# A change to a kernel

A Trainium2 kernel in raw Bass. Each change is traced through the code before it is run; then its result is given, and at the end why.

## The inputs

From the reference program:

~~~python
D_MODEL = 1024
BATCH = 1
SEQ = 512
DEPTH = 2
N_BRANCH = 4
BRANCH_WIDTH = D_MODEL // 2
POOL_WINDOWS = (2, 4, 8, 16)
POOL_GROUPS = len(POOL_WINDOWS)
POOL_GROUP_DIM = BRANCH_WIDTH // POOL_GROUPS
HGRN_HEAD_DIM = 128
HGRN_HEADS = BRANCH_WIDTH // HGRN_HEAD_DIM
HGRN_CHUNK = 64
GMLP_CHUNK = 128
GMLP_GROUPS = 4
GMLP_GROUP_DIM = BRANCH_WIDTH // GMLP_GROUPS
FOX_HEAD_DIM = 128
FOX_HEADS = BRANCH_WIDTH // FOX_HEAD_DIM
FOX_BLOCK = 128
N_IN = BRANCH_WIDTH * (1 + 4 + 2 + 3) + FOX_HEADS
PEER_HEADS = 8
PEER_N_KEYS = 128
PEER_N_EXPERTS = PEER_N_KEYS * PEER_N_KEYS
PEER_TOPK = 16
PEER_QUERY_DIM = 256
PEER_HALF = PEER_QUERY_DIM // 2
PEER_BLOCK = 128
ALPHA = (2.0 * DEPTH) ** 0.25
BETA = (8.0 * DEPTH) ** -0.25
LN_EPS = 1e-5
RMS_EPS = 1e-6
NEG_BIG = -1e30
kernel_name = "hybrid_pool_hgrn2_gmlp_fox_peer_deepnorm"
_drawn_inputs = setup_inputs
def setup_inputs(seed: int = 0) -> dict:
    key = jax.random.key(seed)
    ks = jax.random.split(key, 24)
    f32 = jnp.float32
    L, D, W = DEPTH, D_MODEL, BRANCH_WIDTH
    def nrm(k, shape, scale):
        return jax.random.normal(k, shape, f32) * scale
    return {
        "x": nrm(ks[0], (BATCH, SEQ, D), 1.0),
        "w_in": nrm(ks[1], (L, D, N_IN), D ** -0.5),
        "b_fox_f": nrm(ks[2], (L, FOX_HEADS), 0.1),
        "pool_w": nrm(ks[3], (L, POOL_GROUPS, POOL_GROUP_DIM, POOL_GROUP_DIM), POOL_GROUP_DIM ** -0.5),
        "pool_scale": 1.0 + nrm(ks[4], (L, W), 0.02),
        "hgrn_lb_logits": nrm(ks[5], (L, W), 0.1),
        "hgrn_norm_g": 1.0 + nrm(ks[6], (L, HGRN_HEAD_DIM), 0.02),
        "gmlp_ln_g": 1.0 + nrm(ks[7], (L, W), 0.02),
        "gmlp_ln_b": nrm(ks[8], (L, W), 0.02),
        "gmlp_ws": nrm(ks[9], (L, GMLP_GROUPS, GMLP_CHUNK, GMLP_CHUNK), 0.02),
        "gmlp_bs": 1.0 + nrm(ks[10], (L, GMLP_GROUPS, GMLP_CHUNK), 0.01),
        "w_gate": nrm(ks[11], (L, D, N_BRANCH * D), D ** -0.5),
        "b_gate": nrm(ks[12], (L, N_BRANCH * D), 0.02),
        "w_branch": nrm(ks[13], (L, N_BRANCH, W, D), BETA * W ** -0.5),
        "w_out": nrm(ks[14], (L, D, D), BETA * D ** -0.5),
        "ln1_g": 1.0 + nrm(ks[15], (L, D), 0.02),
        "ln1_b": nrm(ks[16], (L, D), 0.02),
        "peer_wq": nrm(ks[17], (L, D, PEER_HEADS * PEER_QUERY_DIM), D ** -0.5),
        "peer_keys": nrm(ks[18], (L, 2, PEER_HEADS, PEER_N_KEYS, PEER_HALF), PEER_HALF ** -0.5),
        "peer_u": nrm(ks[19], (L, PEER_N_EXPERTS, D), D ** -0.5),
        "peer_v": nrm(ks[20], (L, PEER_N_EXPERTS, D), BETA),
        "ln2_g": 1.0 + nrm(ks[21], (L, D), 0.02),
        "ln2_b": nrm(ks[22], (L, D), 0.02),
    }
def setup_inputs(seed=0):
    import zlib
    import numpy as np
    out = dict(_drawn_inputs(seed))
    spreads = {}
    factors = {'b_fox_f': 3.092,
     'pool_scale': 3.573,
     'hgrn_lb_logits': 8.0,
     'hgrn_norm_g': 4.133,
     'gmlp_ln_g': 29.332,
     'gmlp_ln_b': 29.96,
     'gmlp_bs': 14.59,
     'b_gate': 4.354}
    for name, (base, spread) in spreads.items():
        noise = np.random.default_rng([zlib.crc32(name.encode()), seed]).standard_normal(out[name].shape)
        drawn = base * np.exp(spread * noise) if base else spread * noise
        out[name] = __import__('jax').numpy.asarray(drawn.astype(out[name].dtype))
    for name, factor in factors.items():
        out[name] = (out[name] * factor).astype(out[name].dtype)
    return out
~~~

## The kernel

This version passes the check below. Parts that the changes do not touch are left out, as marked.

~~~python
import math
from contextlib import ExitStack
import concourse.bass as bass
from concourse import mybir
F32 = mybir.dt.float32
F32R = mybir.dt.float32r
U32 = mybir.dt.uint32
U16 = mybir.dt.uint16
ALU = mybir.AluOpType
ACT = mybir.ActivationFunctionType
AX = mybir.AxisListType.X
ds = bass.ds
P = 128
D_MODEL = 1024
SEQ = 512
DEPTH = 2
KT = D_MODEL // P
NT = SEQ // P
W = D_MODEL // 2
WT = W // P
# ... lines 21 to 31 left out
LEVELS = (64, 32, 16, 8)
# ... lines 33 to 37 left out
TD = SEQ - FAR
# ... lines 39 to 44 left out
NG_AHEAD = AHEAD_ROUTE + AHEAD_SPREAD
# ... lines 46 to 51 stand in the diff
FAR_PER_GROUP = FAR_DOTS + (13,) * 6 + (4,) * 11 + (3,) * 2 + (0,) * 2
WIDE = 4
N_CAND = WIDE * TOPK + (TOPK - WIDE) * WIDE
T_POOL, T_HQ, T_GU, T_FQ, T_HF, T_FK = range(6)
N_HI, N_HG, N_GV, N_FV = range(4)
W_IN_ORDER = (0, 1, 5, 7, 2, 8, 3, 4, 6, 9)
def make_link(eng, sem, start=0):
# ... lines 59 to 65 left out
def as_f32(v):
    return v.bitcast(F32)
def matmul_split(nc, out, lhsT, rhs, first, last):
    (lh, ll), (rh, rl) = lhsT, rhs
    nc.tensor.matmul(out, lh, rl, start=first, stop=False)
    nc.tensor.matmul(out, lh, rh, start=False, stop=False)
    return nc.tensor.matmul(out, ll, rh, start=False, stop=last)
def matmul_high(nc, out, high, rhs, first):
    rh, rl = rhs
    nc.tensor.matmul(out, high, rl, start=first, stop=False)
    nc.tensor.matmul(out, high, rh, start=False, stop=False)
def build_program(nc, a):
    with ExitStack() as whole:
# ... lines 79 to 90 left out
        sem = Signals()
        layers_seen = {}
        def sb(ctx, name, shape, dt=F32, side="left"):
            n = layers_seen[name] = layers_seen.get(name, -1) + 1
            return ctx.enter_context(nc.sbuf_tensor(f"{name}_{n}" if n else name, shape, dt, side=side))
        bank = [whole.enter_context(nc.psum_tensor(f"bank{i}", [P, 512], F32)) for i in range(8)]
        pool_rc = sb(whole, "pool_rc", [P, WT, 16])
        one_minus_lb = sb(whole, "one_minus_lb", [P, DEPTH, WT])
        head_sel = sb(whole, "head_sel", [P, WT])
        minus_rest = sb(whole, "minus_rest", [P, DEPTH, WT])
        sb(whole, "to_512", [P, 8])
        xh = sb(whole, "xT_high", [P, KT, SEQ], F32R)
        xl = sb(whole, "xT_low", [P, KT, SEQ], F32R)
        ident = sb(whole, "ident", [P, P])
        iota_row = sb(whole, "iota_row", [P, P])
        lvl_mask = sb(whole, "lvl_mask", [P, len(LEVELS) + 1, P])
        neg_mask = sb(whole, "neg_mask", [P, P], F32R)
        ident_r = sb(whole, "ident_r", [P, P], F32R)
# ... lines 109 to 178 left out
        x_far = sb(whole, "x_far", [P, D_MODEL], side="right")
# ... lines 180 to 184 left out
        class Norm:
# ... lines 186 to 226 left out
            def high(self, act, t):
                for half in range(2):
                    act.wait_ge(self.s["turned"], 2 * t + half + 1)
                    nc.scalar.activation(xh[:, 4 * half:4 * half + 4, t * P:(t + 1) * P],
                                         bank[2 * t + half][:].rearrange("p (q n) -> p q n", q=4), ACT.Copy).then_inc(self.s["high_done"], 1)
            def low(self, dve, t):
                for half in range(2):
                    part = (slice(None), slice(4 * half, 4 * half + 4), slice(t * P, (t + 1) * P))
                    dve.wait_ge(self.s["high_done"], 2 * t + half + 1)
                    nc.vector.tensor_tensor(xl[part], bank[2 * t + half][:].rearrange("p (q n) -> p q n", q=4), as_f32(xh[part]),
                                            ALU.subtract).then_inc(self.s["low_done"], 1)
# ... lines 238 to 244 stand in the diff
                raw = first_block[0].rearrange("p (r k n) -> p r k n", r=2, n=512)
                wh, wl = ([v.rearrange("p (k n) -> p k n", n=512), sb(ctx, name, [P, KT, 512], F32R)[:]]
                          for name, v in zip(("in_wh", "in_wl"), first_block[1:]))
# ... lines 248 to 250 left out
                early = projT[:].rearrange("p b q n -> p (b q n)")
                parts = [early[:, D_MODEL * i:D_MODEL * j] for i, j in ((0, 3), (3, 5), (5, 6), (6, 7))]
# ... lines 253 to 258 stand in the diff
                once = {n: sem(f"cn_{n}") for n in ("ident_done", "dve_chain", "pool_chain", "lb_in", "lb_shift", "lb_expd", "rc_seed")}
                def block_of(j, b):
                    return 2 * n_T + b if j == 0 else 2 * n_T + 2 + b
                with nc.Block() as block:
# ... lines 263 to 381 left out
                    def _(act):
# ... lines 383 to 386 left out
                        def high(j, b):
                            if isinstance(j, int) and j == 1:
                                act.wait_ge(mm_done, 7 + b)
                            elif not isinstance(j, int) or j:
                                act.wait_ge(mm_done, 8 * j + 4 * b - 4)
                            for r in range(2):
                                act.wait_ge(loaded[r], 32 * j + 16 * b + 16)
                                nc.scalar.activation(wh[b][:, 4 * r:4 * r + 4, :], raw[:, r], ACT.Copy).then_inc(w_high, 1)
# ... lines 395 to 407 left out
                        high(1, 1)
                        if layer == 0:
                            constants(nc, None, None, act, once, lbl, lb_work, lb_exp)
# ... lines 411 to 416 stand in the diff
                        def copy(o, i):
# ... lines 418 to 420 left out
                        def low(j, b):
                            for r in range(2):
                                dve.wait_ge(w_high, 4 * j + 2 * b + r + 1)
                                nc.vector.tensor_tensor(wl[b][:, 4 * r:4 * r + 4, :], raw[:, r], as_f32(wh[b][:, 4 * r:4 * r + 4, :]),
                                                        ALU.subtract).then_inc(w_low, 1)
# ... lines 426 to 439 left out
                        low(1, 1)
                        if layer == 0:
                            constants(nc, None, dve, None, once, lbl, lb_work, lb_exp)
# ... lines 443 to 448 stand in the diff
                    def _(pool):
# ... lines 450 to 454 left out
        def query_stage(layer, merged, early, keys, mixed, qT, load_next, raw, wo_in):
            with ExitStack() as ctx:
                wh = sb(ctx, "qs_wh", [P, KT * D_MODEL], F32R)
                wl = sb(ctx, "qs_wl", [P, KT * D_MODEL], F32R)
                wo_raw, wo_h, wo_l = (v[:].rearrange("p (k n) -> p k n", n=D_MODEL) for v in (raw, wh, wl))
# ... lines 460 to 465 left out
                loaded, w_high, w_low, mm_done, kept = (pj[n] for n in ("loaded", "w_high", "w_low", "mm_done", "kept"))
# ... lines 467 to 568 left out
                        def high(i, b):
                            if i:
                                act.wait_ge(mm_done, 4 * b + 4)
                            elif b:
                                act.wait_ge(s["sum_ready"], NT)
                            else:
                                act.wait_ge(wo_half, 2)
                            for r in range(2):
                                act.wait_ge(loaded[r], 32 * i + 16 * b + 16)
                                nc.scalar.activation(wq_h[:, b, 4 * r:4 * r + 4, :], wq_raw[:, r], ACT.Copy).then_inc(w_high, 1)
# ... lines 579 to 603 left out
                        def low(i, b, parts=range(2)):
                            for r in parts:
                                dve.wait_ge(w_high, 4 * i + 2 * b + r + 1)
                                nc.vector.tensor_tensor(wq_l[:, b, 4 * r:4 * r + 4, :], wq_raw[:, r], as_f32(wq_h[:, b, 4 * r:4 * r + 4, :]),
                                                        ALU.subtract).then_inc(w_low, 1)
# ... lines 609 to 638 left out
        peer = None
        kept = ExitStack()
        first_block = [sb(kept, "first_raw", [P, KT * 512], side="right")[:], sb(kept, "first_high", [P, KT * 512], F32R, side="right")[:],
                       sb(kept, "first_low", [P, KT * 512], F32R, side="right")[:]]
        for layer in range(DEPTH):
            with ExitStack() as upper:
                with ExitStack() as mix:
                    projT = sb(mix, "projT", [P, 6, 4, SEQ])
                    mixing = Signals()
                    with ExitStack() as ctx:
                        projN = sb(ctx, "projN", [P, 4, NT, W])
                        ffT = sb(ctx, "ffT", [WT, SEQ])
                        with ExitStack() as c2:
# ... lines 652 to 663 stand in the diff
                    ur = merged[:].rearrange("p k n -> p (k n)").rearrange("p (c k n) -> p c k n", c=EC, k=KT)
                    projecting = ExitStack()
                    w_raw = sb(projecting, "w_raw", [P, 4 * D_MODEL], side="right")
                    entered = [signal for name, signal in sem.named.items() if name[:3] in ("ln_", "pj_")]
                    def clear_entered(pool):
                        for signal in entered:
# ... lines 670 to 676 stand in the diff
                    def load(sp, r):
                        half = slice(EC // 2 * r, EC // 2 * (r + 1))
                        sp.dma_start(ur[:, half], a["peer_u"][layer, group, :, half]).then_inc(peer(f"{stage}_u_in{r}"), 16)
                    return load
                far = Far(nc, a, layer, sb, peer, upper, x_far)
                with ExitStack() as ffn:
# ... lines 683 to 685 left out
                    with ExitStack() as ctx:
# ... lines 687 to 691 left out
                        def load_next(sp):
# ... lines 693 to 702 left out
                    storing = spread_stage(nc, a, layer, sb, peer, bank, (xh, xl), u, first_u("ex", 0), iota_row, rowT, colT, gateT)
                first_block = [merged[:].rearrange("p k n -> p (k n)"), *(v[:].rearrange("p c k n -> p (c k n)") for v in (uh, ul))]
                def closing_norm(ctx):
                    return Norm(ctx, "cl", first_block[0][:, 0:DT * D_MODEL].rearrange("p (t d) -> p t d", d=D_MODEL), None,
# ... lines 707 to 727 stand in the diff
        gate_mm = sem("mg_gate_mm")
# ... lines 729 to 742 left out
                    body(KT * m + 2 * i + b, 2 * i + b, b)
# ... lines 744 to 754 stand in the diff
            return slice(KT if isinstance(n, int) and n < GATES_AHEAD else 0, KW)
        def round_of(n, b):
            if isinstance(n, int):
                return 16 * (n // 2) + 16 if n < GATES_AHEAD else 16 * (n // 2)
            return 8 * (n - b)
        with nc.Block() as block:
            @block.sync
            def _(sp):
# ... lines 763 to 781 left out
                for m in range(2, 4):
# ... lines 783 to 786 left out
                    with sp.Fori(2 if m == 2 else 0, KT // 2) as i:
                        for b in range(2):
                            n = KT * m + 2 * i + b
                            sp.wait_ge(w_low, n + 1)
# ... lines 791 to 795 left out
            def _(pe):
                pe.sem_inc(br_mm, 2)
                for m in range(4):
                    if m:
                        pe.wait_ge(br_low, branches_rounded(m))
# ... lines 801 to 814 stand in the diff
                            pe.wait_ge(w_high, n + 1)
# ... lines 816 to 818 left out
                            pe.wait_ge(w_low, n + 3)
# ... lines 820 to 822 left out
                        else:
                            pe.wait_ge(w_low, n + 3)
                        if not isinstance(n, int) or n > GATES_AHEAD:
                            pe.wait_ge(gated, n + 1)
                            for k in range(KT):
                                mm = matmul_split(nc, bank[b][:], (wh[:, b, k, :], wl[:, b, k, :]), (xh[:, k, :], xl[:, k, :]),
                                                  k == 0, k == KT - 1)
# ... lines 830 to 836 stand in the diff
            @block.scalar
            def _(act):
                act.sem_inc(gated, 2)
# ... lines 840 to 847 stand in the diff
                    if isinstance(n, int) and n in (GATES_AHEAD, GATES_AHEAD + 1):
                        act.wait_ge(full_in[b], 16)
# ... lines 850 to 858 stand in the diff
                        split_branch(m + 1)
                    def sigmoids(n, dt, b, last=False):
                        here = isinstance(n, int) and n < GATES_AHEAD
# ... lines 862 to 866 left out
                        nc.scalar.activation(gate[:, b, :], gate[:, b, :] if here else bank[b][:], ACT.Sigmoid, bias=b_gate[:, dt, m:m + 1] if isinstance(dt, int) else b_gate[:, ds(dt, 1), m]).then_inc(gated, 1)
# ... lines 868 to 880 left out
            def _(dve):
                V = nc.vector
                dve.sem_inc(w_low, 2)
                dve.sem_inc(prods, 2)
                dve.sem_inc(added, 2)
                def split_branch(m, k=None):
                    if m == 2:
# ... lines 888 to 907 stand in the diff
                    def products(n, dt, b, last=False):
# ... lines 909 to 911 left out
                        if m == 0:
                            V.tensor_tensor(merged[:, dt, :], gate[:, b, :], bank[2 + b][:], ALU.mult).then_inc(prods, 1)
                            V.engine_nop().then_inc(added, 1)
                        else:
                            V.tensor_tensor(prod[:, b, :], gate[:, b, :], bank[2 + b][:], ALU.mult).then_inc(prods, 1)
# ... lines 917 to 930 left out
class HiddenAhead:
    def __init__(self, nc, a, layer, ctx, sb, sem, bank, x, u, load_next, stage, first, groups, next_stage):
        self.nc, self.a, self.layer, self.bank, self.x, self.first = nc, a, layer, bank, x, first
        self.ur, self.uh, self.ul = u
        self.load_next, self.groups = load_next, groups
# ... lines 936 to 944 left out
    def load(self, sp, n, r):
        H = EC // 2
# ... lines 947 to 949 left out
    def store(self, sp, n, r):
        H = EC // 2
        sp.wait_ge(self.h_act, EC * n + H * r + H + 4)
        sp.dma_start(self.a["hidden"][self.first + n, :, H * r:H * r + H], self.hid[:, H * r:H * r + H]).then_inc(self.h_out[r], 16)
    def load_for_next_stage(self, sp, groups, r):
        H = EC // 2
# ... lines 956 to 969 left out
    def high(self, act, n, c):
        act.wait_ge(self.u_in[c // (EC // 2)], 16 * n + 16)
        act.wait_ge(self.h_mm, EC * n + c + 1)
        self.nc.scalar.activation(self.uh[:, c], self.ur[:, c], ACT.Copy).then_inc(self.u_high, 1)
    def low(self, eng, n, c):
        eng.wait_ge(self.u_high, EC * n + c + 1)
        eng.tensor_tensor(self.ul[:, c], self.ur[:, c], as_f32(self.uh[:, c]), ALU.subtract).then_inc(self.u_low, 1)
    def multiply(self, pe, n, c, part=slice(0, KT)):
        xh, xl = self.x
# ... lines 979 to 994 left out
        xh, xl = self.x
# ... lines 996 to 1011 left out
        self.gate = sb(ctx, "far_gate", [P, PAIRS])
# ... lines 1013 to 1035 left out
        V = self.nc.vector
# ... lines 1037 to 1046 left out
def route_stage(nc, a, layer, sb, sem, bank, qT, keys, x, u, load_next, ident, iota_row, rowT, colT, gateT, far):
    H, K = PEER_HEADS, TOPK
# ... lines 1049 to 1063 left out
        gate = sb(ctx, "pgate", [P, H, K])
# ... lines 1065 to 1148 left out
                def exponentials(t):
                    act.wait_ge(shifted, t + 1)
                    nc.scalar.activation(gate[:], gate[:], ACT.Exp).then_inc(expd, 1)
# ... lines 1152 to 1269 left out
        ahead = HiddenAhead(nc, a, layer, ctx, sb, sem, bank, x, u, load_next, "sp", AHEAD_ROUTE, AHEAD_SPREAD, "ex")
# ... lines 1271 to 1391 left out
def experts_stage(nc, a, layer, sb, sem, bank, xh, xl, u, far, storing, projected, closing_norm, first_block, pj):
    V, A = nc.vector, nc.scalar.activation
    H = EC // 2
    with ExitStack() as ctx:
        ur, uh, ul = u
        wh = sb(ctx, "w_high", [P, 2, EC, TD], F32R)
# ... lines 1398 to 1402 left out
        wl = sb(ctx, "w_low", [P, 2, EC, TD], F32R)
# ... lines 1404 to 1415 left out
        w_high = sem("ex_w_high")
        w_low = sem("ex_w_low")
# ... lines 1418 to 1423 left out
        norm = closing_norm(ctx)
# ... lines 1425 to 1435 left out
        with nc.Block() as block:
# ... lines 1437 to 1636 left out
            def _(dve):
# ... lines 1638 to 1710 left out
                else:
                    norm.low(dve, 0)
                    for r in range(2):
# ... lines 1714 to 1720 stand in the diff
    with ExitStack() as ctx:
        tmp = [sb(ctx, f"tmp{i}", [P, WT, SEQ]) for i in range(2)]
        gl_wh = sb(ctx, "gl_wh", [P, 2, KT, P], F32R)
        gl_wl = sb(ctx, "gl_wl", [P, 2, KT, P], F32R)
# ... lines 1725 to 1731 left out
        bs_row = sb(ctx, "bs_row", [P, WT, P])
# ... lines 1733 to 1743 stand in the diff
        rms = sb(ctx, "rms", [P, NT, WT])
# ... lines 1745 to 1762 left out
        o_mm, o_kept, ds_mm, s_upd, ss_ready, ss_sqrt, o_normed, o_turned = (
            sem(f"mx_{n}") for n in ("o_mm", "o_kept", "ds_mm", "s_upd", "ss_ready", "ss_sqrt", "o_normed", "o_turned"))
        fz_abs, fz_log, c_ready = (sem(f"mx_{n}") for n in ("fz_abs", "fz_log", "c_ready"))
        bias_mm, bias_added, att_zero = (sem(f"mx_{n}") for n in ("bias_mm", "bias_added", "att_zero"))
        fx_mm, fx_max, fx_exp, fx_p, fx_turned, fx_pt, fx_o, fx_kept = (
            sem(f"mx_{n}") for n in ("fx_mm", "fx_max", "fx_exp", "fx_p", "fx_turned", "fx_pt", "fx_o", "fx_kept"))
        gl_in = [sem(f"mx_gl_in{b}") for b in range(2)]
        gl_out = [sem(f"mx_gl_out{b}") for b in range(2)]
        gl_high, gl_low, gl_mm, gl_ready = (sem(f"mx_gl_{n}") for n in ("high", "low", "mm", "ready"))
        chain = sem("mx_chain")
        chain_a = sem("mx_chain_a")
        UNITS = WT * NT
        after = ([(("level", i), 2) for i in range(NL + 1)] + [(("keys", 0), 1)] + [(("tile", t), 1) for t in range(NT)]
                 + [(("norm", 0), 2)])
        first_step, at = {}, 0
        for part, count in after:
# ... lines 1779 to 1781 left out
        def fox_steps(step, part):
            for s in first_step[part]:
                step(s)
        def raw_gate(n):
            return gl_raw[:, n % 2] if 0 < n < GATES_EARLY else spare[:].rearrange("p (k n) -> p k n", n=P)
# ... lines 1787 to 1805 stand in the diff
                if n >= GATES_EARLY:
                    pe.wait_ge(gl_ready, n)
# ... lines 1808 to 1819 stand in the diff
                pe.wait_ge(gl_low, n + 1)
            for k_in in range(start, stop):
                mm = matmul_split(nc, bank_of_gate(n)[:], (gl_wh[:, n % 2, k_in, :], gl_wl[:, n % 2, k_in, :]),
                                  (x[0][:, k_in, :], x[1][:, k_in, :]), k_in == 0, k_in == KT - 1)
            if stop == KT:
                mm.then_inc(gl_mm, 1)
        def keep_gate(act, n):
            act.wait_ge(gl_mm, n + 1)
            if n >= 2:
                act.wait_ge(gl_out[n % 2], 16 * (n // 2))
            nc.scalar.activation(gl_kept[:, n % 2, :], bank_of_gate(n)[:], ACT.Copy).then_inc(gl_ready, 1)
            if n + 2 < GATES_AHEAD:
                high_gate(act, n + 2)
        with nc.Block() as block:
# ... lines 1834 to 1839 stand in the diff
                        ("lng", lng, a["gmlp_ln_g"][layer]),
                        ("lnb", lnb_row, a["gmlp_ln_b"][layer].partition_broadcast(P)),
                        ("ws", ws, a["gmlp_ws"][layer]), ("normg", norm_g, a["hgrn_norm_g"][layer])):
                    sp.dma_start(dst[:], src).then_inc(params_in[name], 16)
# ... lines 1844 to 1850 stand in the diff
                for b in range(2):
                    sp.dma_start(spare[:].rearrange("p (b k n) -> p b k n", b=2, n=P)[:, b],
                                 a["w_merge"][layer, 0, b, :, KT:]).then_inc(mg_loaded[b], 16)
                for n in range(GATES_AHEAD - 2, GATES_AHEAD):
                    sp.wait_ge(gl_ready, n + 1)
# ... lines 1856 to 1869 left out
            def _(pe):
# ... lines 1871 to 1897 left out
                def fox(s, between=()):
                    if s + 1 < UNITS:
                        logits(s + 1)
                    for n, start, stop in between:
                        multiply_gate(pe, n, start, stop)
                    if 0 <= s - 2 < UNITS:
                        turn(s - 2)
                    if 0 <= s - 3 < UNITS:
                        attend(s - 3)
# ... lines 1907 to 1950 left out
                for i in range(NL + 1):
# ... lines 1952 to 1954 left out
                    for t in range(NT):
                        at = NT * i + t
# ... lines 1957 to 1963 stand in the diff
                        mm.then_inc(lvl_mm, 1)
                    fox_and_gates(("level", i))
                pe.wait_ge(kd_x, 1)
                for t in range(NT):
                    at = NT * (NL + 1) + t
                    if t < 3:
                        pe.wait_ge(att_done, at - 2)
# ... lines 1971 to 1978 left out
                for t in range(NT):
# ... lines 1980 to 1996 left out
                    mm.then_inc(o_mm, 1)
# ... lines 1998 to 2017 stand in the diff
                        if s >= 3:
# ... lines 2019 to 2032 stand in the diff
                act.wait_ge(fones_done, 1)
                A(fz[0:WT, :], ffT[:], ACT.Abs, bias=b_fox[:, 0:1]).then_inc(fz_abs, 1)
# ... lines 2035 to 2088 left out
                for t in range(NT):
                    act.wait_ge(kd_turned, t + 1)
                    A(tmp[1][:, t, :], bank[(NT * (NL + 1) + t) % 3][:], ACT.Copy).then_inc(kd_kept, 1)
                fox(10)
                keep_gate(act, 12)
                for t in range(NT):
                    act.wait_ge(o_mm, t + 1)
                    A(tmp[0][:, t, :], bank[t % 2][:], ACT.Copy).then_inc(o_kept, 1)
# ... lines 2097 to 2114 stand in the diff
                def forget_of_head(h):
                    return V.tensor_scalar(forget_q[:, h % 2, :], fz[:], head_sel[:, h:h + 1], None, ALU.mult)
                def fox(s):
                    if s < UNITS:
                        cols = (s % NT + 1) * P
                        dve.wait_ge(fx_mm, s + 1)
                        V.tensor_reduce(fmax[:, s:s + 1], bank[4 + s % 2][:, 0:cols], AX, ALU.max, negate=True).then_inc(fx_max, 1)
                    n = s - 1
                    if 0 <= n < UNITS:
                        cols = (n % NT + 1) * P
                        dve.wait_ge(fx_exp, n + 1)
                        link(V.reciprocal(fsum[:, n:n + 1], fsum[:, n:n + 1]))
                        V.tensor_scalar(prob[:, n % 3, 0:cols], prob[:, n % 3, 0:cols], fsum[:, n:n + 1], None,
                                        ALU.mult).then_inc(fx_p, 1)
                    if s % NT == 0 and 0 < s // NT < WT - 1:
                        forget_of_head(s // NT + 1).then_inc(c_ready, 1)
                def blocks(v, r):
                    return v.rearrange("p h (n two r) -> p (h n) two r", two=2, r=r)
                def exponents(i):
# ... lines 2134 to 2140 left out
                    V.tensor_tensor(x[:, :, 1, :], b[:, :, 1, :], anchor, ALU.subtract).then_inc(lvl_d, 1)
                src = pin
                for i, w in enumerate(POOL_WINDOWS):
# ... lines 2144 to 2147 left out
                    V.tensor_tensor(pin[:, i, 0:16], prob[:, 0, 0:16], pin[:, i, 0:16], ALU.subtract)
                    V.scalar_tensor_tensor(out=pin[:, i, 16:], in0=dst[:, i, 16:], scalar=1.0 / w,
# ... lines 2150 to 2158 stand in the diff
                low_gate(dve, 2)
# ... lines 2160 to 2184 left out
                high_at, low_at = (slice(r, r + WT) for r in FORGET_ROWS[2:])
                rest = slice(FORGET_ROWS[1], FORGET_ROWS[1] + WT)
                V.tensor_scalar(forget_k[high_at, :], decayed, -1.0, None, ALU.mult)
# ... lines 2188 to 2199 stand in the diff
                for g in range(WT):
# ... lines 2201 to 2268 left out
                for t in range(NT - 1):
# ... lines 2270 to 2279 left out
                    ins.then_inc(s_upd, 1)
# ... lines 2281 to 2299 stand in the diff
def kernel(**inputs):
# ... lines 2301 to 2344 left out
~~~

## The check

Each version is built for the chip and then run in the instruction-level simulator with its race detector on. The run must end, and the outputs must be finite and agree with the reference within bounds. A version can fail by a data race, a semaphore race, a deadlock, NaN or inf, wrong values, a read of memory that it has not written, or a refusal by the build. The simulator fills memory that was never written with NaN and refuses most reads of bytes that still belong to an earlier tile. The race detector takes semaphore waits and drains, with what follows from them, as order. Queue order serves between TensorE's matmuls and transposes, except in the row-tile case below; on another engine it does not order a compute instruction's write after an earlier compute instruction's read, whatever the distance. It also counts as data races, when nothing orders them, two engines on one PSUM bank and 32-partition quadrant, reads included; two matmuls from different row tiles of one tiling mode into one bank and quadrant; and two Pool instructions in which different Q7 cores both read or both write the same 16 partitions, the cores being counted from each operand's start partition. A wait on an engine's compute instruction covers its earlier compute instructions. Most reads of SBUF or PSUM bytes last written under another tensor's name are refused, padding included.

## Change 1, to the kernel above

~~~diff
--- before.py
+++ after.py
@@ -46,6 +46,7 @@
 NG_FULL = NG - NG_AHEAD
 GATES_EARLY = 6
 GATES_AHEAD = 16
+GATE0_AT = (1408, 2432)
 N_EXPERTS = P * P
 RING = 5
 FAR_DOTS = (13,) * 8 + (12,) * 2
@@ -238,7 +239,7 @@
         def project_sems():
             return dict(loaded=[sem(f"pj_w_loaded{r}") for r in range(2)], w_high=sem("pj_w_high"), w_low=sem("pj_w_low"),
                         mm_done=sem("pj_mm_done"), kept=(sem("pj_kept_a"), sem("pj_kept_v")))
-        def enter_stage(layer, projT, projN, w_ff, ffT, peer_before, load_next, first_block):
+        def enter_stage(layer, projT, projN, w_ff, ffT, peer_before, load_next, first_block, gate0_raw, gate0, signals):
             n_T, n_N = 3, 2
             n_pairs = n_T + n_N
             with ExitStack() as ctx:
@@ -253,6 +254,7 @@
                 norm = Norm(ctx, "in", parts[0].rearrange("p (t d) -> p t d", d=D_MODEL),
                             parts[1].rearrange("p (t d) -> p t d", d=D_MODEL), parts[2], parts[3], rows_at=(1, 64))
                 s, pj = norm.s, project_sems()
+                gate0_in, gate0_high, gate0_low = signals
                 loaded, w_high, w_low, mm_done, kept = (pj[n] for n in ("loaded", "w_high", "w_low", "mm_done", "kept"))
                 small_in, small_h, small_l = sem("pj_small_in"), sem("pj_small_h"), sem("pj_small_l")
                 x_in = [sem(f"ln_in{t}") for t in range(NT)]
@@ -411,6 +413,9 @@
                         pairs_after_first(act, high, copy, scaled, 0)
                         act.wait_ge(small_in, 16)
                         nc.scalar.activation(sh[:], w_ff[:], ACT.Copy).then_inc(small_h, 1)
+                        act.wait_ge(mm_done, 8 * n_pairs - 4)
+                        act.wait_ge(gate0_in, 16)
+                        nc.scalar.activation(gate0[0], gate0_raw, ACT.Copy).then_inc(gate0_high, 1)
                     @block.vector
                     def _(dve):
                         link = make_link(dve, s["chain"])
@@ -443,6 +448,8 @@
                         pairs_after_first(dve, low, copy, scaled, 1)
                         dve.wait_ge(small_h, 1)
                         nc.vector.tensor_tensor(sl[:], w_ff[:], as_f32(sh[:]), ALU.subtract).then_inc(small_l, 1)
+                        dve.wait_ge(gate0_high, 1)
+                        nc.vector.tensor_tensor(gate0[1], gate0_raw, as_f32(gate0[0]), ALU.subtract).then_inc(gate0_low, 1)
                         dve.wait_ge(mm_done, 8 * n_pairs + 1)
                         nc.vector.tensor_copy(ffT[:], bank[0][0:WT, :])
                     @block.gpsimd
@@ -652,12 +659,16 @@
                             w_ff = sb(c2, "w_ff", [P, KT, WT], side="right")
                             def load_gate(sp):
                                 sp.dma_start(x_far[:].rearrange("p (k n) -> p k n", n=P), a["w_merge"][layer, 0, 0, :, 0:KT]).then_inc(mixing("mx_gl_in0"), 16)
-                            enter_stage(layer, projT, projN, w_ff, ffT, peer, load_gate, first_block)
+                            gate0_raw = x_far[:].rearrange("p (k n) -> p k n", n=P)
+                            gate0 = [first_block[1][:, at:at + KT * P].rearrange("p (k n) -> p k n", n=P)
+                                     for at in GATE0_AT]
+                            signals = [mixing(f"mx_gl_{n}") for n in ("in0", "high", "low")]
+                            enter_stage(layer, projT, projN, w_ff, ffT, peer, load_gate, first_block, gate0_raw, gate0, signals)
                         kept.close()
                         if peer:
                             peer.release()
-                        mg_loaded = [sem(f"mg_loaded{b}") for b in range(2)]
-                        mixer_stage(nc, a, layer, sb, mixing, mg_loaded, bank, (xh, xl), x_far, projT, projN, ffT, ident, ident_r, lvl_mask, neg_mask, head_sel,
+                        merging = ([sem(f"mg_loaded{b}") for b in range(2)], *(sem(f"mg_{n}") for n in ("w_high", "w_low", "br_high", "br_low")))
+                        first_w = mixer_stage(nc, a, layer, sb, mixing, merging, gate0, bank, (xh, xl), x_far, projT, projN, ffT, ident, ident_r, lvl_mask, neg_mask, head_sel,
                                     pool_rc, scan_keep, one_minus_lb, minus_rest, fmax, fsum)
                     kept = ExitStack()
                     merged = sb(kept, "merged", [P, KT, SEQ], side="right")
@@ -670,7 +681,7 @@
                             pool.sem_clear(signal)
                         mixing.clear(pool)
                     wo_in = [sem(f"wo_in{j}") for j in range(4)]
-                    merge_stage(nc, a, layer, sb, sem, bank, projT, xh, xl, x_far, merged, w_raw, wo_in, clear_entered)
+                    merge_stage(nc, a, layer, sb, sem, bank, projT, xh, xl, x_far, first_w, merged, w_raw, wo_in, clear_entered)
                     mixing.release()
                 peer = Signals()
                 def first_u(stage, group):
@@ -707,21 +718,23 @@
                                 far.rows[:, 0, :], far.rows[:, 1, :])
                 experts_stage(nc, a, layer, sb, peer, bank, xh, xl, u, far, storing, sem, closing_norm, first_block, project_sems())
         kept.close()
-def merge_stage(nc, a, layer, sb, sem, bank, projT, xh, xl, spare, merged, wo_raw, wo_in, clear_entered):
+def merge_stage(nc, a, layer, sb, sem, bank, projT, xh, xl, spare, first_w, merged, wo_raw, wo_in, clear_entered):
     KW = KT + WT
     with ExitStack() as ctx:
         brh = sb(ctx, "brh", [P, 2, WT, SEQ], F32R)
         brl = sb(ctx, "brl", [P, 2, WT, SEQ], F32R)
+        wh = sb(ctx, "mg_wh", [P, 2, KW, P], F32R)
+        sb(ctx, "to_first_w", [P, 3 * SEQ])
+        prod = sb(ctx, "prod", [P, 2, SEQ])
+        gate = sb(ctx, "gate", [P, 2, SEQ])
         raw = sb(ctx, "mg_raw", [P, 2, KW, P])
-        wh = sb(ctx, "mg_wh", [P, 2, KW, P], F32R)
         wl = sb(ctx, "mg_wl", [P, 2, KW, P], F32R)
         b_gate = sb(ctx, "b_gate", [P, KT, 4])
-        gate = sb(ctx, "gate", [P, 2, SEQ])
-        prod = sb(ctx, "prod", [P, 2, SEQ])
         loaded = [sem(f"mg_loaded{b}") for b in range(2)]
         logits_in = [sem(f"mg_logits_in{b}") for b in range(2)]
         full_in = [sem(f"mg_full_in{b}") for b in range(2)]
         bias_in = sem("mg_bias_in")
+        last_head = sem("mg_last_head")
         br_high, br_low = sem("mg_br_high"), sem("mg_br_low")
         w_high = sem("mg_w_high")
         w_low = sem("mg_w_low")
@@ -744,11 +757,13 @@
         THIRD_AT = KT + 1
         first_full = projT[:, 4:6].rearrange("p j h t -> p j (h t)")[:, :, 0:KW * P].rearrange("p j (k n) -> p j k n", n=P)
         def raw_of(n, b):
-            if isinstance(n, int) and n < 2:
-                return spare[:].rearrange("p (b k n) -> p b k n", b=2, n=P)[:, n]
             if isinstance(n, int) and n in (GATES_AHEAD, GATES_AHEAD + 1):
                 return first_full[:, b]
             return raw[:, b, needed(n)]
+        def rounded(n, b):
+            if isinstance(n, int) and n < 2:
+                return [w[:, WT * n:WT * n + WT] for w in first_w]
+            return wh[:, b, KT:], wl[:, b, KT:]
         def branches_rounded(m):
             return WT + 1 if m == 1 else 2 * WT + m - 1
         def needed(n):
@@ -801,14 +816,11 @@
                     def multiply(n, dt, b):
                         if isinstance(n, int) and n == 0:
                             pe.wait_ge(w_high, 1)
+                            pe.wait_ge(br_low, WT)
+                            pe.wait_ge(w_low, 2)
                             for k in range(WT):
-                                pe.wait_ge(br_high, k + 1)
-                                nc.tensor.matmul(bank[2][:], wh[:, 0, KT + k, :], brh[:, 0, k, :], start=k == 0, stop=False)
-                            pe.wait_ge(w_low, 3)
-                            for k in range(WT):
-                                pe.wait_ge(br_low, k + 1)
-                                nc.tensor.matmul(bank[2][:], wh[:, 0, KT + k, :], brl[:, 0, k, :], start=False, stop=False)
-                                mm = nc.tensor.matmul(bank[2][:], wl[:, 0, KT + k, :], brh[:, 0, k, :], start=False, stop=k == WT - 1)
+                                mm = matmul_split(nc, bank[2][:], [w[:, k, :] for w in rounded(n, b)], (brh[:, 0, k, :], brl[:, 0, k, :]),
+                                                  k == 0, k == WT - 1)
                             mm.then_inc(br_mm, 1)
                             return
                         if isinstance(n, int) and n == GATES_AHEAD:
@@ -830,7 +842,7 @@
                             mm.then_inc(gate_mm, 1)
                         pe.wait_ge(prods, n + 1)
                         for k in range(WT):
-                            mm = matmul_split(nc, bank[2 + b][:], (wh[:, b, KT + k, :], wl[:, b, KT + k, :]),
+                            mm = matmul_split(nc, bank[2 + b][:], [w[:, k, :] for w in rounded(n, b)],
                                               (brh[:, m % 2, k, :], brl[:, m % 2, k, :]), k == 0, k == WT - 1)
                         mm.then_inc(br_mm, 1)
                     units(pe, m, multiply)
@@ -840,8 +852,9 @@
                 def split_branch(m, parts=None):
                     if m >= 2:
                         act.wait_ge(br_mm, KT * (m - 1) + 2)
-                    parts = parts or ([slice(k, k + 1) for k in range(WT)] if m == 0 else [slice(0, WT)])
-                    for part in parts:
+                    if m == T_FQ:
+                        act.wait_ge(last_head, 1)
+                    for part in parts or [slice(0, WT)]:
                         nc.scalar.activation(brh[:, m % 2, part], projT[:, m, part], ACT.Copy).then_inc(br_high, 1)
                 def high(n, b):
                     act.wait_ge(br_mm, n + 1)
@@ -850,9 +863,7 @@
                     else:
                         act.wait_ge(loaded[b], round_of(n, b))
                     nc.scalar.activation(wh[:, b, needed(n)], raw_of(n, b), ACT.Copy).then_inc(w_high, 1)
-                high(0, 0)
-                split_branch(0)
-                high(1, 1)
+                nc.scalar.activation(projT[:, T_FQ, WT - 1, :], bank[7][:], ACT.Copy).then_inc(last_head, 1)
                 act.wait_ge(bias_in, 16)
                 for m in range(4):
                     if m in (0, 2):
@@ -888,20 +899,15 @@
                         dve.wait_ge(br_high, WT + 2 + k)
                         V.tensor_tensor(brl[:, 0, k], projT[:, 2, k], as_f32(brh[:, 0, k]), ALU.subtract).then_inc(br_low, 1)
                         return
-                    if m:
+                    else:
+                        if m == T_FQ:
+                            dve.wait_ge(last_head, 1)
                         dve.wait_ge(br_high, branches_rounded(m))
                         V.tensor_tensor(brl[:, m % 2], projT[:, m], as_f32(brh[:, m % 2]), ALU.subtract).then_inc(br_low, 1)
-                        return
-                    for k in range(WT):
-                        dve.wait_ge(br_high, k + 1)
-                        V.tensor_tensor(brl[:, 0, k], projT[:, 0, k], as_f32(brh[:, 0, k]), ALU.subtract).then_inc(br_low, 1)
                 def low(n, b):
                     dve.wait_ge(w_high, n + 1)
                     V.tensor_tensor(wl[:, b, needed(n)], raw_of(n, b), as_f32(wh[:, b, needed(n)]),
                                     ALU.subtract).then_inc(w_low, 1)
-                low(0, 0)
-                split_branch(0)
-                low(1, 1)
                 for m in range(4):
                     if m in (0, 2):
                         split_branch(m + 1)
@@ -1714,7 +1720,7 @@
                         dve.wait_ge(pj["w_high"], r + 1)
                         V.tensor_tensor(next_low[:, 4 * r:4 * r + 4, :], next_raw[:, r], as_f32(next_high[:, 4 * r:4 * r + 4, :]),
                                         ALU.subtract).then_inc(pj["w_low"], 1)
-def mixer_stage(nc, a, layer, sb, sem, mg_loaded, bank, x, spare, projT, projN, ffT, ident, ident_r, lvl_mask, neg_mask, head_sel,
+def mixer_stage(nc, a, layer, sb, sem, merging, gate0, bank, x, spare, projT, projN, ffT, ident, ident_r, lvl_mask, neg_mask, head_sel,
                 pool_rc, scan_keep, one_minus_lb, minus_rest, fmax, fsum):
     V = nc.vector
     NL = len(LEVELS)
@@ -1733,11 +1739,13 @@
         lnb_row = sb(ctx, "lnb_row", [P, W])
         fz = sb(ctx, "fz", [P, SEQ])
         forget_q = sb(ctx, "forget_q", [P, 2, SEQ], F32R)
+        probT = sb(ctx, "probT", [P, 2, SEQ])
         forget_k = sb(ctx, "forget_k", [P, SEQ], F32R)
         prob = sb(ctx, "prob", [P, 3, SEQ])
-        probT = sb(ctx, "probT", [P, 2, SEQ])
         pin, q, k, gu, fq, fk = (projT[:, j] for j in (T_POOL, T_HQ, T_HF, T_GU, T_FQ, T_FK))
         val, hg, gv, fv = (projN[:, j] for j in (N_HI, N_HG, N_GV, N_FV))
+        brh0, brl0 = val.bitcast(F32R), gv.bitcast(F32R)
+        mg_loaded, mg_w_high, mg_w_low, mg_br_high, mg_br_low = merging
         cumb = sb(ctx, "cumb", [P, WT, SEQ])[:]
         decay = sb(ctx, "decay", [P, WT, NT])
         ss = sb(ctx, "ss", [P, NT, WT])
@@ -1787,19 +1795,19 @@
         def load_gate(sp, n):
             if n > GATES_EARLY:
                 sp.wait_ge(gl_low, n)
-            elif n >= 2:
+            elif n > 2:
                 sp.wait_ge(gl_low, n - 1)
             sp.dma_start(raw_gate(n), a["w_merge"][layer, n // KT, n % KT, :, 0:KT]).then_inc(gl_in[n % 2], 16)
         def high_gate(act, n):
             act.wait_ge(gl_in[n % 2], 16 * (n // 2) + 16)
-            if n >= 2:
+            if n > 2:
                 act.wait_ge(gl_mm, n - 1)
             nc.scalar.activation(gl_wh[:, n % 2], raw_gate(n), ACT.Copy).then_inc(gl_high, 1)
         def low_gate(dve, n):
             dve.wait_ge(gl_high, n + 1)
             nc.vector.tensor_tensor(gl_wl[:, n % 2], raw_gate(n), as_f32(gl_wh[:, n % 2]), ALU.subtract).then_inc(gl_low, 1)
         def bank_of_gate(n):
-            return bank[n % 2] if n < GATES_EARLY else bank[3]
+            return bank[n % 2] if n < GATES_EARLY - 1 else bank[3]
         keeps_after = {0: 6, 2: 7, 4: 8}
         def multiply_gate(pe, n, start=0, stop=KT):
             if start == 0:
@@ -1808,12 +1816,13 @@
                 elif n >= 2:
                     pe.wait_ge(gl_ready, n - 1)
             if start == 0 and stop == KT:
+                w_high, w_low = (gl_wh[:, n % 2], gl_wl[:, n % 2]) if n else gate0
                 pe.wait_ge(gl_high, n + 1)
                 for k_in in range(KT):
-                    matmul_high(nc, bank_of_gate(n)[:], gl_wh[:, n % 2, k_in, :], (x[0][:, k_in, :], x[1][:, k_in, :]), k_in == 0)
+                    matmul_high(nc, bank_of_gate(n)[:], w_high[:, k_in, :], (x[0][:, k_in, :], x[1][:, k_in, :]), k_in == 0)
                 pe.wait_ge(gl_low, n + 1)
                 for k_in in range(KT):
-                    mm = nc.tensor.matmul(bank_of_gate(n)[:], gl_wl[:, n % 2, k_in, :], x[0][:, k_in, :], start=False, stop=k_in == KT - 1)
+                    mm = nc.tensor.matmul(bank_of_gate(n)[:], w_low[:, k_in, :], x[0][:, k_in, :], start=False, stop=k_in == KT - 1)
                 mm.then_inc(gl_mm, 1)
                 return
             if start == 0:
@@ -1834,6 +1843,7 @@
             @block.sync
             def _(sp):
                 load_gate(sp, 1)
+                load_gate(sp, 2)
                 for name, dst, src in (
                         ("bfox", b_fox, a["b_fox_f"][layer]), ("poolw", pool_w, a["pool_w"][layer]),
                         ("pools", pool_scale, a["pool_scale"][layer]),
@@ -1844,7 +1854,8 @@
                 sp.dma_start(bs_row[:].rearrange("p g t -> p (g t)"),
                              a["gmlp_bs"][layer].partition_broadcast(P)).then_inc(params_in["bs"], 16)
                 for n in range(GATES_AHEAD - 2):
-                    load_gate(sp, n + 2)
+                    if n:
+                        load_gate(sp, n + 2)
                     sp.wait_ge(gl_ready, n + 1)
                     sp.dma_start(a["gate_logits"][n], gl_kept[:, n % 2, :]).then_inc(gl_out[n % 2], 16)
                 sp.wait_ge(gl_low, GATES_AHEAD)
@@ -1957,7 +1968,7 @@
                         if at >= 3:
                             pe.wait_ge(att_done, at - 2)
                         elif t == 0:
-                            pe.wait_ge(gl_ready, GATES_EARLY)
+                            pe.wait_ge(gl_ready, GATES_EARLY - 1)
                         for h in range(WT):
                             mm = nc.tensor.matmul(bank[at % 3][:, h * P:(h + 1) * P], kk[:, h, t * P:(t + 1) * P],
                                                   qq[:, h, t * P:(t + 1) * P], start=True, stop=True)
@@ -1998,20 +2009,22 @@
                     fox_and_gates(("tile", t))
                 fox_and_gates(("norm", 0))
                 multiply_gate(pe, *gates_last)
+                fox(17)
                 pe.wait_ge(o_normed, 1)
                 for t in range(NT):
                     for h in range(WT):
                         mm = nc.tensor.transpose(bank[t if t < 3 else 4][:, h * P:(h + 1) * P], tmp[0][:, t, h * P:(h + 1) * P], ident[:])
                     mm.then_inc(o_turned, 1)
-                fox_steps(fox, ("end", 0))
+                fox(18)
             @block.scalar
             def _(act):
                 A = nc.scalar.activation
                 link = make_link(act, chain_a)
-                def fox(s):
+                def keep_head(s):
                     if s > 3 and (s - 3) % NT == 0:
                         act.wait_ge(fx_o, s - 3)
                         A(fq[:, (s - 3) // NT - 1, :], bank[7][:], ACT.Copy).then_inc(fx_kept, 1)
+                def exponentials(s):
                     if s < UNITS:
                         cols = (s % NT + 1) * P
                         act.wait_ge(fx_max, s + 1)
@@ -2019,14 +2032,17 @@
                             act.wait_ge(fx_turned, s - 2)
                         A(prob[:, s % 3, 0:cols], bank[4 + s % 2][:, 0:cols], ACT.Exp, bias=fmax[:, s:s + 1],
                           accum_out=fsum[:, s:s + 1]).then_inc(fx_exp, 1)
-                    n = s - 2
+                def keep_turned(n):
                     if 0 <= n < UNITS:
                         cols = (n % NT + 1) * P
                         act.wait_ge(fx_turned, n + 1)
                         if n >= 2:
                             act.wait_ge(fx_o, n - 1)
                         A(probT[:, n % 2, 0:cols], bank[6][:, 0:cols], ACT.Copy).then_inc(fx_pt, 1)
-                high_gate(act, 0)
+                def fox(s):
+                    keep_head(s)
+                    exponentials(s)
+                    keep_turned(s - 2)
                 A(flat(k), flat(k), ACT.Sigmoid, scale=-1.0).then_inc(sig_done, 1)
                 high_gate(act, 1)
                 act.wait_ge(params_in["bfox"], 16)
@@ -2097,18 +2113,26 @@
                     fox_steps(fox, ("tile", t))
                     if t == 2:
                         keep_gate(act, 13)
+                keep_head(15)
+                exponentials(15)
                 keep_gate(act, 14)
+                keep_turned(13)
                 act.wait_ge(ss_ready, 1)
                 A(rms[:], ss[:], ACT.Sqrt).then_inc(ss_sqrt, 1)
-                fox(15)
-                fox(16)
+                keep_turned(14)
+                act.wait_ge(mg_loaded[0], 16)
+                act.wait_ge(mg_loaded[1], 16)
+                act.wait_ge(gl_mm, 15)
+                A(gl_wh[:, 0], spare[:].rearrange("p (k n) -> p k n", n=P), ACT.Copy).then_inc(mg_w_high, 2)
+                act.wait_ge(o_mm, NT)
+                A(brh0, projT[:, T_POOL], ACT.Copy).then_inc(mg_br_high, WT)
+                keep_gate(act, 15)
+                keep_turned(15)
                 act.wait_ge(params_in["normg"], 16)
-                keep_gate(act, 15)
                 for t in range(NT):
                     act.wait_ge(o_turned, t + 1)
                     A(q[:, :, t * P:(t + 1) * P], bank[t if t < 3 else 4][:].rearrange("p (h n) -> p h n", h=WT), ACT.Copy,
                       scale=norm_g[:, 0:1])
-                fox_steps(fox, ("end", 0))
             @block.vector
             def _(dve):
                 link = make_link(dve, chain)
@@ -2150,9 +2174,8 @@
                                            in1=pin[:, i, 16:], op0=ALU.mult, op1=ALU.subtract).then_inc(diff_ready, 1)
                     dve.wait_ge(diff_ready, i + 1)
                     src = dst
-                    if i < 2:
-                        low_gate(dve, i)
                     if i == 1:
+                        low_gate(dve, 1)
                         dve.wait_ge(params_in["bfox"], 16)
                         dve.wait_ge(fz_abs, 1)
                         link(V.tensor_scalar(ffT[:], ffT[:], b_fox[:, 0:1], 0.0, ALU.add, ALU.min))
@@ -2188,12 +2211,12 @@
                 link(V.tensor_copy(forget_q[0:WT, 1, :], decayed))
                 link(V.tensor_tensor(fz[rest, :], decayed, as_f32(forget_q[0:WT, 1, :]), ALU.subtract))
                 V.tensor_scalar(forget_k[low_at, :], fz[rest, :], -1.0, None, ALU.mult)
+                low_gate(dve, 5)
                 forget_of_head(0)
                 forget_of_head(1).then_inc(c_ready, 1)
                 dve.wait_ge(params_in["bs"], 16)
                 dve.wait_ge(bias_mm, 1)
                 V.tensor_tensor(bs_row[:], bs_row[:], bank[2][:].rearrange("p (g n) -> p g n", g=WT), ALU.add).then_inc(bias_added, 1)
-                low_gate(dve, 5)
                 dve.wait_ge(params_in["lng"], 16)
                 dve.wait_ge(bias_added, 1)
                 dve.wait_ge(gu_act, 1)
@@ -2281,19 +2304,25 @@
                     fox_steps(fox, ("tile", t))
                 low_gate(dve, 15)
                 fox_steps(fox, ("tile", NT - 1))
+                fox(15)
                 dve.wait_ge(o_kept, NT)
                 sq = cumb
                 link(V.tensor_tensor(sq, tmp[0][:], tmp[0][:], ALU.mult))
                 link(V.tensor_reduce(ss[:], sq.rearrange("p t (h n) -> p t h n", h=WT), AX, ALU.add))
                 V.tensor_scalar(ss[:], ss[:], 1.0 / P, RMS_EPS, ALU.mult, ALU.add).then_inc(ss_ready, 1)
-                fox_steps(fox, ("norm", 0))
+                fox(16)
                 dve.wait_ge(ss_sqrt, 1)
                 link(V.reciprocal(rms[:], rms[:]))
                 o4 = tmp[0][:].rearrange("p t (h n) -> p (t h) n", h=WT)
                 link(V.tensor_tensor(o4, o4, rms[:].rearrange("p t h -> p (t h)").unsqueeze(2).to_broadcast([P, NT * WT, P]), ALU.mult))
                 dve.wait_ge(hg_act, 1)
                 V.tensor_tensor(tmp[0][:], tmp[0][:], hg, ALU.mult).then_inc(o_normed, 1)
-                fox_steps(fox, ("end", 0))
+                dve.wait_ge(mg_w_high, 2)
+                V.tensor_tensor(gl_wl[:, 0], spare[:].rearrange("p (k n) -> p k n", n=P), as_f32(gl_wh[:, 0]),
+                                ALU.subtract).then_inc(mg_w_low, 2)
+                dve.wait_ge(mg_br_high, WT)
+                V.tensor_tensor(brl0, projT[:, T_POOL], as_f32(brh0), ALU.subtract).then_inc(mg_br_low, WT)
+    return gl_wh[:, 0], gl_wl[:, 0]
 def _layout(x, shape, order):
     import numpy as np
     return np.ascontiguousarray(np.asarray(x).reshape(shape).transpose(order))
~~~

### Trace

1. Hunks in order.
- `GATE0_AT = (1408, 2432)`: two offsets into `first_block[1]`.
- `enter_stage`: new arguments; ACT and DVE split gate 0 from `x_far` into `gate0`, with semaphores `mx_gl_in0/high/low`.
- Caller: `gate0` views, a `merging` tuple of `mg_` semaphores, and `first_w` returned by the mixer and passed to the merge.
- `merge_stage` allocation: `wh` moved up, a 6 KiB `to_first_w` pad, `prod` and `gate` moved before `raw`.
- `raw_of`, `rounded`, `multiply`: n = 0, 1 take weights from `first_w`.
- Merge ACT: `high(0,0)`, `split_branch(0)`, `high(1,1)` removed; `bank[7]` copied to `projT[:, T_FQ, WT - 1]` with `last_head`.
- Merge DVE: `low(0,0)`, `split_branch(0)`, `low(1,1)` removed.
- Mixer: `probT` moved; `brh0`, `brl0` views of `projN`; gate 0 no longer split there; gate 5 goes to bank 3; the Fox tail is reordered; merge weights and branch 0 are split at the end.

2. Gate 0 in the enter stage. `act.wait_ge(mm_done, 8 * n_pairs - 4)` is 36, with five pairs of two blocks at four counts each. The last b = 0 block ends at 36, and it is the last reader of `wh[0]`, which is `first_block[1]`. `gate0` covers elements 1408 to 2432 and 2432 to 3456, inside 4096. The DVE remainder waits `gate0_high` 1. The mixer reads through the same view, so the tensor name is the same as the writer's. Whether a mixer tensor reaches those bytes after `kept.close()` depends on allocations left out; this stays open.

3. Gate counters. `gl_high` and `gl_low` enter the mixer at 1. ACT then does gate 1 (2), then gate 2, which needs `gl_in[0]` at 32; `load_gate(sp, 2)` follows gate 0's 16. The dropped wait for n = 2 is sound: `gl_wh[:, 0]` and `gl_raw[:, 0]` have not been used by gate 0, since it lives in `gate0` and `x_far`. The loop's `if n:` skips the second load of gate 2. Counts agree.

4. Bank of gate 5: now bank 3, as for 6 and up. The level matmuls on banks 0 to 2 wait `gl_ready` 5 rather than 6, which covers gates 0 to 4. Gate 5 begins after `gl_ready` 4 at least by `pe.wait_ge(gl_ready, n - 1)`. Gate 6 waits `gl_ready` 6 by the printed `if n >= GATES_EARLY: pe.wait_ge(gl_ready, n)`. Any other user of bank 3 around gate 5 is in left-out lines.

5. Does the reordered Fox tail deadlock? ACT `exponentials(15)` needs `fx_max` 16, from DVE `fox(15)`, placed before the `o_kept` wait. ACT `keep_gate(14)` needs `gl_mm` 15, then `keep_turned(13)` feeds PE `attend(13)` in `fox(16)`; the earlier order had the same gate in front of step 15's probT copy. The ACT `ss_ready` wait needs DVE `fox(15)` and `o_kept` 4, both behind it. DVE `fox(16)` normalises unit 15 after `fx_exp` 16. PE then does `gates_last`, and `fox(17)` needs `fx_p` 16 and `keep_turned(14)`. ACT `keep_turned(15)` comes after `keep_gate(15)`, whose product precedes `fox(17)` on PE. PE `fox(18)` attends unit 15. No cycle shows in the printed lines.

6. Could the `mg_loaded` waits stall? SP loads `spare` after `gl_low` 16 and after gate 13 is kept; `low_gate(dve, 15)` stands before DVE `fox(15)`. Both increments of 16 arrive without needing gate 14 or 15. ACT writes `gl_wh[:, 0]` after `gl_mm` 15, that is, after gate 14, its last even reader. DVE writes `gl_wl[:, 0]` after `mg_w_high`. Closed.

7. `brh0 = val.bitcast(F32R)` is `projN[:, 0]`. The write waits `o_mm` at NT, and a wait on PE covers its earlier reads of `val`. `brl0` is `projN[:, 2]`, written after `mg_br_high`. Both are legal SBUF operands of ACT and DVE with shape [128, 4, 512].

8. Left-side layout of the merge, in KiB from the end of `projT`. Mixer era: `projN` 0 to 32, `ffT` 32 to 34, `tmp` 34 to 50, `gl_wh` 50 to 58, `gl_wl` 58 to 66. Merge era: `brh` 0 to 16, `brl` 16 to 32, `wh` 32 to 44, pad 44 to 50, `prod` 50 to 54, `gate` 54 to 58, `raw` 58 to 70, `wl` 70 to 82. So `brh[:, 0]` lands on `projN[:, 0]` and `brl[:, 0]` on `projN[:, 2]` exactly. `first_w` lies under `prod` and under `raw[:, 0, 0:8]`. Early gates load only `raw[:, b, KT:]`, and `prod` is written only from m = 1. Those bytes hold their values, and they are read as views of `gl_wh` and `gl_wl`, the names that wrote them. The extra pad of 6 KiB fits or not according to tensors that are partly left out.

9. Who writes `brh[:, 0]` and `brl[:, 0]` in the merge before the first product? PE at n = 0 waits `w_high` 1, `br_low` 4 and `w_low` 2. All three counts come from the mixer. It then reads `(brh[:, 0, k, :], brl[:, 0, k, :])`. These are the new tensors `brh = sb(ctx, "brh", [P, 2, WT, SEQ], F32R)` and `brl`, allocated by the merge under names of their own. The removed `split_branch(0)` was the only write to half 0 under those names before m = 2. In the loop `if m in (0, 2): split_branch(m + 1)` writes half 1 (m = 1, then 3); half 0 is next written for m = 2.

10. The bytes read were therefore last written by `A(brh0, projT[:, T_POOL], ...)` and the DVE `brl0` subtract, both through `projN`. Does the check accept that? Its statement is that most reads of bytes last written under another tensor's name are refused, and a matmul's operand is read here. `first_w` and `gate0` are passed on as views and keep their names; no such view is passed for branch 0. `mixer_stage` returns only `gl_wh[:, 0], gl_wl[:, 0]`. Equal addresses and equal values do not help. The first matmul of the merge, k = 0 with `brl[:, 0, 0, :]`, already meets the refusal, in layer 0, on every schedule.

11. Remaining places. `last_head`: `bank[7]` is read at the merge's start after the mixer's block and is not among the banks the printed merge products use (0 to 3); `split_branch(T_FQ)` waits `last_head` on both engines. `w_high` is 2 on entry, as after the old `high(0,0)` and `high(1,1)`; `w_low` is 2 plus `sem_inc` 2, as before. `br_high` and `br_low` enter at WT, as `branches_rounded(1) = WT + 1` expects.

12. Weighing: the open points (space, `gate0` bytes against mixer tensors, other users of bank 3) are only possible, and nothing printed fails there. The read of `brh[:, 0]` and `brl[:, 0]` at the merge's first product is certain: it takes bytes written as `projN`, which still belong to an earlier tensor. The forecast is a refused read of another tile's data.

Verdict before the run: it reads memory that it has not written, or goes out of bounds (chance of passing: 7 in 100).

### Result

The version read memory that it had not written, or went out of bounds.

~~~text
RuntimeError: Attempt to read data for sbuf tensor brl (id: 73) accessed memory that's potentially conflicting with
  - projN (line 96, 
~~~

## Why change 1 failed

Another version passed the same check. Against the failing version (the hunks that bear on the fault; 3 others are left out):

~~~diff
--- before.py
+++ after.py
@@ -764,6 +764,8 @@
             if isinstance(n, int) and n < 2:
                 return [w[:, WT * n:WT * n + WT] for w in first_w]
             return wh[:, b, KT:], wl[:, b, KT:]
+        def high_of(m, k):
+            return first_branch[:, k, :] if m == 0 and k < 2 else brh[:, m % 2, k, :]
         def branches_rounded(m):
             return WT + 1 if m == 1 else 2 * WT + m - 1
         def needed(n):
@@ -813,14 +815,18 @@
                 for m in range(4):
                     if m:
                         pe.wait_ge(br_low, branches_rounded(m))
+                    branch = [[high_of(m, k) for k in range(WT)], [brl[:, m % 2, k, :] for k in range(WT)]]
                     def multiply(n, dt, b):
                         if isinstance(n, int) and n == 0:
                             pe.wait_ge(w_high, 1)
-                            pe.wait_ge(br_low, WT)
-                            pe.wait_ge(w_low, 2)
+                            pe.wait_ge(w_low, 3)
                             for k in range(WT):
-                                mm = matmul_split(nc, bank[2][:], [w[:, k, :] for w in rounded(n, b)], (brh[:, 0, k, :], brl[:, 0, k, :]),
-                                                  k == 0, k == WT - 1)
+                                pe.wait_ge(br_high, k + 1)
+                                for i, w in enumerate(rounded(n, b)):
+                                    nc.tensor.matmul(bank[2][:], w[:, k, :], branch[0][k], start=k == i == 0, stop=False)
+                            for k in range(WT):
+                                pe.wait_ge(br_low, k + 1)
+                                mm = nc.tensor.matmul(bank[2][:], rounded(n, b)[0][:, k, :], branch[1][k], start=False, stop=k == WT - 1)
                             mm.then_inc(br_mm, 1)
                             return
                         if isinstance(n, int) and n == GATES_AHEAD:
@@ -843,7 +849,7 @@
                         pe.wait_ge(prods, n + 1)
                         for k in range(WT):
                             mm = matmul_split(nc, bank[2 + b][:], [w[:, k, :] for w in rounded(n, b)],
-                                              (brh[:, m % 2, k, :], brl[:, m % 2, k, :]), k == 0, k == WT - 1)
+                                              (branch[0][k], branch[1][k]), k == 0, k == WT - 1)
                         mm.then_inc(br_mm, 1)
                     units(pe, m, multiply)
             @block.scalar
@@ -863,6 +869,7 @@
                     else:
                         act.wait_ge(loaded[b], round_of(n, b))
                     nc.scalar.activation(wh[:, b, needed(n)], raw_of(n, b), ACT.Copy).then_inc(w_high, 1)
+                split_branch(0, [slice(k, k + 1) for k in range(2, WT)])
                 nc.scalar.activation(projT[:, T_FQ, WT - 1, :], bank[7][:], ACT.Copy).then_inc(last_head, 1)
                 act.wait_ge(bias_in, 16)
                 for m in range(4):
@@ -899,15 +906,20 @@
                         dve.wait_ge(br_high, WT + 2 + k)
                         V.tensor_tensor(brl[:, 0, k], projT[:, 2, k], as_f32(brh[:, 0, k]), ALU.subtract).then_inc(br_low, 1)
                         return
-                    else:
+                    if m:
                         if m == T_FQ:
                             dve.wait_ge(last_head, 1)
                         dve.wait_ge(br_high, branches_rounded(m))
                         V.tensor_tensor(brl[:, m % 2], projT[:, m], as_f32(brh[:, m % 2]), ALU.subtract).then_inc(br_low, 1)
+                        return
+                    for k in range(WT):
+                        dve.wait_ge(br_high, k + 1)
+                        V.tensor_tensor(brl[:, 0, k], projT[:, 0, k], as_f32(high_of(0, k)), ALU.subtract).then_inc(br_low, 1)
                 def low(n, b):
                     dve.wait_ge(w_high, n + 1)
                     V.tensor_tensor(wl[:, b, needed(n)], raw_of(n, b), as_f32(wh[:, b, needed(n)]),
                                     ALU.subtract).then_inc(w_low, 1)
+                split_branch(0)
                 for m in range(4):
                     if m in (0, 2):
                         split_branch(m + 1)
@@ -1744,8 +1756,7 @@
         prob = sb(ctx, "prob", [P, 3, SEQ])
         pin, q, k, gu, fq, fk = (projT[:, j] for j in (T_POOL, T_HQ, T_HF, T_GU, T_FQ, T_FK))
         val, hg, gv, fv = (projN[:, j] for j in (N_HI, N_HG, N_GV, N_FV))
-        brh0, brl0 = val.bitcast(F32R), gv.bitcast(F32R)
-        mg_loaded, mg_w_high, mg_w_low, mg_br_high, mg_br_low = merging
+        mg_loaded, mg_w_high, mg_w_low, mg_br_high = merging
         cumb = sb(ctx, "cumb", [P, WT, SEQ])[:]
         decay = sb(ctx, "decay", [P, WT, NT])
         ss = sb(ctx, "ss", [P, NT, WT])
@@ -2124,8 +2135,8 @@
                 act.wait_ge(mg_loaded[1], 16)
                 act.wait_ge(gl_mm, 15)
                 A(gl_wh[:, 0], spare[:].rearrange("p (k n) -> p k n", n=P), ACT.Copy).then_inc(mg_w_high, 2)
-                act.wait_ge(o_mm, NT)
-                A(brh0, projT[:, T_POOL], ACT.Copy).then_inc(mg_br_high, WT)
+                act.wait_ge(fx_mm, UNITS)
+                A(forget_q[:], projT[:, T_POOL, 0:2], ACT.Copy).then_inc(mg_br_high, 2)
                 keep_gate(act, 15)
                 keep_turned(15)
                 act.wait_ge(params_in["normg"], 16)
@@ -2320,9 +2331,7 @@
                 dve.wait_ge(mg_w_high, 2)
                 V.tensor_tensor(gl_wl[:, 0], spare[:].rearrange("p (k n) -> p k n", n=P), as_f32(gl_wh[:, 0]),
                                 ALU.subtract).then_inc(mg_w_low, 2)
-                dve.wait_ge(mg_br_high, WT)
-                V.tensor_tensor(brl0, projT[:, T_POOL], as_f32(brh0), ALU.subtract).then_inc(mg_br_low, WT)
-    return gl_wh[:, 0], gl_wl[:, 0]
+    return (gl_wh[:, 0], gl_wl[:, 0]), forget_q
 def _layout(x, shape, order):
     import numpy as np
     return np.ascontiguousarray(np.asarray(x).reshape(shape).transpose(order))
~~~

The merge allocates its own `brh` and `brl`, but the change removes `split_branch(0)` on both engines, the only write of half 0 under those names before m = 2. Branch 0 is instead written in the mixer through `brh0, brl0 = val.bitcast(F32R), gv.bitcast(F32R)`, views of `projN`. At n = 0 PE passes `w_high` 1, `br_low` 4 and `w_low` 2. The first matmul of `matmul_split` pairs `lh` with `rl`, so it reads `brl[:, 0, 0, :]`, whose last writer is `projN`. The message names that pair. The unsuffixed names mean layer 0. The deciding rule is the check's: most reads of bytes last written under another tensor's name are refused, this matmul's among them.

The repair drops both `projN` writes. DVE writes `brl[:, 0, k]` in the merge, ACT writes `brh` for k = 2 and 3, and k = 0 and 1 are read as `forget_q`, the name under which ACT wrote them in the mixer. That satisfies the naming rule by real writes and kept names.

A chip has no tensor names. `brl` starts 16 KiB past the end of `projT`, exactly at `projN[:, 2]`, and `brh` starts at `projN[:, 0]`, so the values would likely be right: only the checker objects. Not run on a chip.

The trace in hindsight. Steps 9 and 10 decided it: no write of half 0 under the merge's names, then the refusal at `brl` in layer 0, as the message says; it does not print k. The layout of step 8 recounts correctly: `brl` at 16 KiB, `first_w` at 50 and 58 KiB.

Step 6 is false in "without needing gate 14 or 15": `sp.wait_ge(gl_low, GATES_AHEAD)` needs both gates loaded and rounded; only their products are not needed.

Steps 2, 4 and 8 left points open on unprinted lines: `gate0` against mixer tensors, other users of bank 3, and space. The failing version was built and reached the merge. The printed hunks of the passing version do not touch the gate 0 placement, bank 3 for gate 5 or the pad, which likely settles these for the check; three of its hunks are not printed.

To carry over. When a change moves work from one stage to an earlier one and relies on two tensors sharing an address, check under which name the bytes were last written: this check refuses most reads under another name even if address and values agree, while a view handed on keeps its name.
